# A change to a kernel

A Trainium2 kernel in Tile. Each change is traced through the code before it is run; then its result is given, and at the end why.

## The inputs

From the reference program:

~~~python
D_MODEL = 1024
BATCH = 1
SEQ = 256
DEPTH = 2
HEAD_DIM = 64
HEADS_PER_GROUP = 8
DILATION_GROUPS = ((128, 1), (512, 4), (2048, 16))
N_GROUPS = len(DILATION_GROUPS)
N_ATTN_HEADS = N_GROUPS * HEADS_PER_GROUP
QKV_WIDTH = N_ATTN_HEADS * HEAD_DIM
ATTN_OUT = HEADS_PER_GROUP * HEAD_DIM
CONV_WIDTH = D_MODEL
CONV_K = 3
D_FF = ((8 * D_MODEL // 3) + 127) // 128 * 128
IN_WIDTH = 3 * QKV_WIDTH + 3 * CONV_WIDTH + 2 * D_MODEL
NUM_BUCKETS = 32
MAX_DISTANCE = 2048
BLOCK = 128
N_SUB = 3
EPS = 1e-6
NEG_INF = -1e30
DEPTH_2 = 1
CHUNK = 64
N_HEADS = 16
N_KV_HEADS = 4
WINDOW = 128
WINDOW_CHUNKS = WINDOW // CHUNK
N_BUCKETS = 32
MAX_DISTANCE_2 = 128
LRU_WIDTH = D_MODEL
LRU_BLOCKS = 16
LRU_BLOCK = LRU_WIDTH // LRU_BLOCKS
CONV_WIDTH_2 = 4
LRU_C = 8.0
D_FF_2 = 2816
RMS_EPS = 1e-6
Q_W = N_HEADS * HEAD_DIM
KV_W = N_KV_HEADS * HEAD_DIM
IN_W = Q_W + 2 * KV_W + 2 * LRU_WIDTH
N_BRANCHES = 2
NEG_INF_2 = -1e30
_drawn_inputs = setup_inputs
def setup_inputs(seed=0):
    out = dict(first_inputs(seed))
    for name, value in second_inputs(seed + 1).items():
        if name != "x":
            out[name + "_2"] = value
    return out
def setup_inputs(seed=0):
    import zlib
    import numpy as np
    out = dict(_drawn_inputs(seed))
    spreads = {}
    factors = {'rg_a_b_2': 4.374, 'attn_sinks_2': 8.0, 'ffn2_post_g_2': 3.552}
    for name, (base, spread) in spreads.items():
        noise = np.random.default_rng([zlib.crc32(name.encode()), seed]).standard_normal(out[name].shape)
        drawn = base * np.exp(spread * noise) if base else spread * noise
        out[name] = __import__('jax').numpy.asarray(drawn.astype(out[name].dtype))
    for name, factor in factors.items():
        out[name] = (out[name] * factor).astype(out[name].dtype)
    return out
~~~

## The kernel

This version passes the check below. Parts that the changes do not touch are left out, as marked.

~~~python
from contextlib import ExitStack
import concourse.bass as bass
import concourse.tile as tile
from concourse import mybir
from concourse._compat import with_exitstack
from concourse.masks import make_identity
F32 = mybir.dt.float32
F32R = mybir.dt.float32r
AF = mybir.ActivationFunctionType
ALU = mybir.AluOpType
AX = mybir.AxisListType
D = 1024
S = 256
DFF = 2816
NF = DFF // 128
EPS = 1e-6
NEG = -1e30
NBUF_RAW = 3
NBUF_W = 5
LEAD = NBUF_W - 1
N_SPECIAL = 12
PCOL = {}
_n = 0
for _name, _w in [
    ("ada_b", 144), ("norm_g", 48), ("final_g", 8), ("conv_w", 48),
    ("pre0", 8), ("pre1", 8), ("pre2", 8), ("post0", 8), ("post1", 8), ("post2", 8),
    ("conv_w_2", 32), ("conv_b_2", 8), ("rg_a_b", 8), ("rg_x_b", 8), ("lam", 8),
    ("b_gate", 16), ("sinks", 16),
]:
    PCOL[_name] = (_n, _n + _w)
    _n += _w
NPAR = _n
TABLE = (0, 0, 1, 2, 3)
def strip_cols(g):
    return slice(256 * g, 256 * g + (256 if g < 4 else 384))
def _ffn_order(i):
    o = []
    for f in range(4 if i == 0 else 0, NF):
        o += [("g", i, f), ("u", i, f)]
    return o + [("d", i, j) for j in range(NF)]
def _mix1_order(l):
    o = [("in", l, 60 + i) for i in range(16)]
    for p in range(4):
        if p % 2 == 0:
            o += [("v", l, g, p // 2, half) for g in range(3) for half in range(2)]
        o += [("in", l, 12 + 4 * g + p) for g in range(3)]
        o += [("in", l, 4 * g + p) for g in range(3)]
    for i in range(8):
        o += [("in", l, 44 + i), ("in", l, 52 + i), ("in", l, 36 + i)]
    o += [("ao", l, i) for i in range(4)]
    o += [("co", l, i) for i in range(8)]
    o += [("wo", l, i) for i in range(8)]
    return o
MIX2_SECOND = [(w[0], int(w[1])) for w in
               "x0 g0 x1 g1 x2 x3 g2 x4 x5 g3 r0 x6 x7 g4 g5 g6 r1 g7".split()]
def _mix2_order():
    o = [("in2", 20 + i) for i in range(8)]
    for kind, i in MIX2_SECOND:
        o.append({"x": ("in2", 12 + i), "g": ("gt", 8 + i), "r": ("rg", i)}[kind])
    o += [("v2", 0), ("v2", 1), ("in2", 8), ("in2", 9)]
    o += [("in2", i) for i in range(8)] + [("gt", i) for i in range(8)]
    o += [("ao2", i) for i in range(8)]
    o += [("lo", i) for i in range(8)]
    o += [("wo2", i) for i in range(8)]
    return o
def _start_order():
    o = []
    for k in range(8):
        o += [("a", 0, 8 + k), ("a", 0, k), ("s", k)]
    return o
def weight_order():
    subs = [(l, s) for l in range(2) for s in range(3)]
    main, ends, extra, busy = [], [], [], set()
    for i, (l, s) in enumerate(subs):
        part = _mix1_order(l) if s == 1 else _ffn_order(2 * l + s // 2)
        ends.append(len(main) + len(part) - (8 if s == 1 else NF))
        busy.update(range(len(main) - 2, len(main) + 14))
        if s == 1:
            busy.update(range(ends[-1] - 9, ends[-1] + 8))
        main += part
        kinds = [(l, s, 2)]
        if i + 1 < len(subs):
            kinds += [(*subs[i + 1], 1), (*subs[i + 1], 0)]
        mods = [[("a", kl, ks * 24 + kind * 8 + j) for j in range(8)] for kl, ks, kind in kinds]
        if i == 0:
            mods = [[t for pair in zip(*mods[:2]) for t in pair], mods[2]]
        extra.append(sum(mods, []))
    at = {}
    free = range(2, ends[0] + NF - 6)
    for j, t in enumerate(extra[0]):
        at.setdefault(free[j * len(free) // len(extra[0])], []).append(t)
    free = [p for p in range(ends[0] + NF, ends[-1] - 6) if p not in busy]
    todo, credit = sum(extra[1:], []), 0.0
    for n, p in enumerate(free):
        due, rate = -(len(sum(extra[1:], [])) - len(todo)), 0.0
        for end, part in zip(ends[1:], extra[1:]):
            due += len(part)
            left = sum(1 for q in free[n:] if q < end - 6)
            if due > 0:
                rate = max(rate, due / left)
        credit += rate
        while todo and credit > 0.999:
            at.setdefault(p, []).append(todo.pop(0))
            credit -= 1.0
    assert not todo
    out = _start_order()
    for i, m in enumerate(main):
        out += [m] + at.get(i, [])
    return out + _ffn_order(4) + _mix2_order() + _ffn_order(5)
@with_exitstack
def tile_two_blocks(ctx: ExitStack, tc: tile.TileContext, wts, xT, cvec, par, tabs, onehot, smask, out):
    nc = tc.nc
    ctx.enter_context(tc.manual_schedule())
    order = weight_order()
    one = ctx.enter_context(tc.tile_pool(name="one", bufs=1))
    rawp = ctx.enter_context(tc.tile_pool(name="rawp", bufs=NBUF_RAW))
    wp = ctx.enter_context(tc.tile_pool(name="wp", bufs=NBUF_W))
    tp = ctx.enter_context(tc.tile_pool(name="tp", bufs=2))
    dramp = ctx.enter_context(tc.tile_pool(name="dramp", bufs=1, space=bass.MemoryType.DRAM))
    psp = ctx.enter_context(tc.tile_pool(name="psp", bufs=1, space=bass.MemoryType.PSUM))
    uid = [0]
    def name(s):
        uid[0] += 1
        return f"{s}_{uid[0]}"
    banks = [list(range(8)), []]
    def psum(label="x"):
        ring = banks[label == "at"]
        ring.append(ring.pop(0))
        return psp.tile([128, 512], F32, tag=f"ps{ring[-1]}", name=name(f"ps_{label}"))
    def divide_banks(n):
        every = banks[0] + banks[1]
        banks[:] = [every[:8 - n], every[8 - n:]]
    def temp(tag, cols=S, bufs=2, dt=F32):
        bufs = 9 if tag == "w" else bufs
        return tp.tile([128, cols], dt, tag=tag, name=name(tag), bufs=bufs)
    x = one.tile([128, 8, S], F32, tag="x", name="x")
    prm = one.tile([128, NPAR], F32, tag="prm", name="prm")
    cs = one.tile([128, D], F32, tag="cs", name="cs")
    modr = one.tile([128, 144], F32, tag="modr", name="modr")
    eff = one.tile([128, 144], F32, tag="eff", name="eff")
    ident = one.tile([128, 128], F32, tag="ident", name="ident")
    ones = one.tile([128, 128], F32, tag="ones", name="ones")
    epst = one.tile([128, 1], F32, tag="epst", name="epst")
    a6 = one.tile([128, 8], F32, tag="a6", name="a6")
    pg = one.tile([128, 24], F32, tag="pg", name="pg")
    spc = one.tile([128, 8], F32, tag="spc", name="spc")
    pga = one.tile([128, 16], F32, tag="pga", name="pga")
    nsink = one.tile([128, 16], F32, tag="nsink", name="nsink")
    hb = one.tile([128, 16], F32, tag="hb", name="hb")
    junk = one.tile([128, 1], F32, tag="junk", name="junk")
    U = [one.tile([128, 3 + S], F32, tag=f"U{i}", name=f"U{i}") for i in range(3)]
    strips = dramp.tile([48, 384], F32, tag="strips", name="strips")
    def P(n, i=None, w=1):
        a, b = PCOL[n]
        return prm[:, a:b] if i is None else prm[:, a + i:a + i + w]
    def blocks(t, n=S):
        return t.rearrange("p (k n) -> p k n", n=n)
    AREA = {"D0": 16, "D1": 18, "D2": 16, "D3": 13, "D4": 8, "D5": 16, "S0": 8}
    def area(tag, cols, dt=F32):
        assert cols <= AREA[tag] * S
        return one.tile([128, cols], dt, tag=tag, name=name(tag))
    V, A = nc.vector, nc.scalar
    def f32(ap):
        return ap.bitcast(F32)
    pending = []
    def later(f):
        pending.append(f)
    def slot():
        now, pending[:] = pending[:], []
        for f in now:
            f()
    def flush():
        while pending:
            slot()
    def split(hi, lo, src):
        A.activation(hi, src, AF.Copy)
        later(lambda: V.tensor_tensor(lo, src, f32(hi), op=ALU.subtract))
    class Stream:
        def __init__(self):
            self.raw, self.ready, self.free = {}, {}, []
            self.dma = self.done = self.pos = 0
            self.late = None
        def load(self):
            if 2 * self.dma < len(order):
                t = rawp.tile([128, 2048], F32, tag="raw", name=f"raw{self.dma}")
                nc.sync.dma_start(t, wts[self.dma])
                self.raw[self.dma] = t
                self.dma += 1
        def prep(self):
            i = self.done
            src = self.raw[i // 2][:, (i % 2) * 1024:(i % 2 + 1) * 1024]
            key = order[i]
            if key[0] == "a":
                col = key[1] * 72 + key[2]
                self.finish()
                V.scalar_tensor_tensor(src, src, 1.0, cs, op0=ALU.mult, op1=ALU.mult,
                                       accum_out=modr[:, col:col + 1])
                if key[1] == 0 and key[2] < 48 and key[2] // 8 != 5:
                    self.modulate(0, key[2] // 24, key[2] % 24 // 8, key[2] % 8, 1)
                elif key[2] % 8 == 7:
                    self.modulate(key[1], key[2] // 24, key[2] % 24 // 8, 0, 8)
            else:
                hi = wp.tile([128, 1024], F32R, tag="whi", name=f"whi{i}")
                lo = wp.tile([128, 1024], F32R, tag="wlo", name=f"wlo{i}")
                A.activation(hi, src, AF.Copy)
                self.ready[i] = (hi, lo)
                self.finish()
                self.late = (i, hi, lo, src)
            self.done += 1
            if i % 2 == 1 or self.done == len(order):
                self.free.append(i // 2)
            while self.free and (self.late is None or self.late[0] // 2 != self.free[0]):
                self.raw.pop(self.free.pop(0))
                self.load()
        def finish(self):
            if self.late is not None:
                _, hi, lo, src = self.late
                V.tensor_tensor(lo, src, f32(hi), op=ALU.subtract)
                self.late = None
        def modulate(self, l, sub, kind, j, w):
            c = l * 72 + sub * 24 + kind * 8 + j
            e = eff[:, c:c + w]
            V.tensor_tensor(e, modr[:, c:c + w], P("ada_b", c, w), op=ALU.add)
            if kind == 1:
                V.scalar_tensor_tensor(e, e, 1.0, P("norm_g", (l * 3 + sub) * 8 + j, w), op0=ALU.add, op1=ALU.mult)
            if kind == 2 and sub != 1:
                V.tensor_scalar(e, e, 0.5, None, op0=ALU.mult)
        def next(self, key):
            while order[self.pos][0] == "a":
                self.pos += 1
            assert order[self.pos] == key, (order[self.pos], key)
            i = self.pos
            lead = LEAD if i >= START else 0
            while self.done < len(order):
                j = self.done
                n = sum(1 for q in range(i + 1, j + 1) if order[q][0] != "a")
                if j > i and (n > lead or lead == 0):
                    break
                self.prep()
            if self.late is not None and self.late[0] == i:
                self.finish()
            self.pos += 1
            hi, lo = self.ready.pop(i)
            return hi.rearrange("p (k n) -> p k n", n=128), lo.rearrange("p (k n) -> p k n", n=128)
    START = len(_start_order())
    ws = Stream()
    hooks = []
    def run_hooks():
        if hooks:
            try:
                next(hooks[0])
            except StopIteration:
                hooks.pop(0)
    def drain_hooks():
        while hooks:
            run_hooks()
    held = {}
    def mm(key, nk, n, src, last=None):
        slot()
        xh, xl, cols = src[:3]
        ps = psum("".join(map(str, key)) + f"n{n}")
        def product(k, w, wl, xh=xh, xl=xl, cols=cols, o=0, done=True):
            a, b = ps[:, o:o + cols], ps[:, o:o + S]
            nc.tensor.matmul(a, w, xh[:, k, :cols], start=k == 0, stop=False)
            nc.tensor.matmul(b, w, xl[:, k, :S], start=False, stop=False)
            nc.tensor.matmul(a, wl, xh[:, k, :cols], start=False, stop=k == nk - 1)
        ws_, rest = [], []
        for k in range(nk):
            b = n * nk + k
            kk = key + (b // 8,)
            if b % 8 == 0 or kk not in held:
                held.clear()
                held[kk] = ws.next(kk)
            hi, lo = held[kk]
            w = hi[:, b % 8], lo[:, b % 8]
            ws_.append(w)
            if last is not None and k == nk - 1:
                rest.append(lambda: product(nk - 1, *ws_[-1]))
            else:
                product(k, *w)
        if last is not None:
            for f in last:
                f()
            if not last:
                last += rest
                run_hooks()
                return ps
            for f in rest:
                f()
        if len(src) > 3:
            if src[5] is not None:
                src[5]()
            for k in range(nk):
                product(k, *ws_[k], src[3], src[4], S, S)
        run_hooks()
        return ps
    class Norm:
        pass
    cur = Norm()
    def rstd_of(acc, tag):
        ps = psum()
        nc.tensor.matmul(ps[:, :S], ones, acc, start=True, stop=True)
        r0, v, t = temp("w"), temp("w"), temp("w")
        r = temp(tag, bufs=1)
        A.activation(r0, ps[:, :S], AF.Abs_reciprocal_sqrt, bias=epst, scale=1.0 / D)
        V.tensor_scalar(v, ps[:, :S], 1.0 / D, EPS, op0=ALU.mult, op1=ALU.add)
        V.tensor_tensor(t, r0, r0, op=ALU.mult)
        V.scalar_tensor_tensor(t, t, -0.5, v, op0=ALU.mult, op1=ALU.mult)
        V.scalar_tensor_tensor(r, t, 1.5, r0, op0=ALU.add, op1=ALU.mult)
        return r
    def preload_root():
        A.activation(junk, epst, AF.Abs_reciprocal_sqrt)
    def square_sum(acc, src, n, scale=None):
        kw = {} if scale is None else {"scale": scale}
        if n == 0:
            A.activation(acc, src, AF.Square, **kw)
            return
        sq = temp("w")
        A.activation(sq, src, AF.Square, **kw)
        later(lambda: V.tensor_tensor(acc, acc, sq, op=ALU.add))
    def enter_start(gain, shift, final=None, by_block=False):
        nonlocal cur
        cur = Norm()
        cur.gain, cur.shift, cur.final = gain, shift, final
        cur.special = 18 if by_block else N_SPECIAL
        cur.double, cur.rstd, cur.waiting = None, None, []
        cur.cols = S + 2 if shift is not None else S
        cur.acc = temp("acc", bufs=1)
        if final is not None:
            cur.acc2 = temp("acc2", bufs=1)
        cur.XH = blocks(one.tile([128, 8 * (S + 2)], F32R, tag="XH", name=name("XH")), S + 2)
        cur.XL = blocks(area("S0", 2048, F32R))
    def enter_shift(n, w):
        sh = cur.shift[:, n:n + w]
        V.tensor_copy(cur.XH[:, n:n + w, S], sh)
        V.tensor_tensor(cur.XH[:, n:n + w, S + 1], sh, f32(cur.XH[:, n:n + w, S]), op=ALU.subtract)
    def enter_block(n, sums=True):
        A.activation(cur.XH[:, n, :S], x[:, n], AF.Copy, scale=cur.gain[:, n:n + 1])
        c = cur
        later(lambda: V.scalar_tensor_tensor(c.XL[:, n], x[:, n], c.gain[:, n:n + 1], f32(c.XH[:, n, :S]),
                                             op0=ALU.mult, op1=ALU.subtract))
        if sums:
            enter_sums(n)
    def enter_sums(n):
        square_sum(cur.acc, x[:, n], n)
        if cur.final is not None:
            square_sum(cur.acc2, x[:, n], n, cur.final[:, n:n + 1])
    def bc(r, n=2):
        return r[:, None, :].to_broadcast([128, n, S])
    def norm_chain():
# ... lines 351 to 357 left out
        else:
# ... lines 359 to 363 left out
            V.tensor_tensor(a2, t, ps[:, :S], op=ALU.mult)
            r0, v, r2 = temp("w"), temp("w"), temp("w")
            A.activation(r0, a2, AF.Abs_reciprocal_sqrt, bias=epst, scale=1.0 / D)
            V.tensor_scalar(v, a2, 1.0 / D, EPS, op0=ALU.mult, op1=ALU.add)
            V.tensor_tensor(t, r0, r0, op=ALU.mult)
            V.scalar_tensor_tensor(t, t, -0.5, v, op0=ALU.mult, op1=ALU.mult)
            V.scalar_tensor_tensor(r2, t, 1.5, r0, op0=ALU.add, op1=ALU.mult)
            c.rstd = temp("rstd", bufs=1)
            V.tensor_tensor(c.rstd, r2, c.rx, op=ALU.mult)
# ... lines 373 to 375 left out
        for n in range(8):
# ... lines 377 to 383 left out
            else:
                split(c.HH[:, n], c.HL[:, n], z)
            yield
        if c.final is not None:
# ... lines 388 to 390 left out
    def when_normed(f):
        if cur.rstd is None:
            cur.waiting.append(f)
        else:
            f()
    def source(i):
        if cur.double and i < 2:
            return (*cur.double, cur.middle if i == 0 else None)
        if i < cur.special:
            return (cur.XH, cur.XL, cur.cols)
        return (cur.HH, cur.HL, S)
# ... lines 402 to 476 left out
    def ffn(i, leave):
# ... lines 478 to 481 left out
        class Act:
            def __init__(self, first):
                self.at = st[first:first + NF]
            def __getitem__(self, idx):
                t, k = self.at[idx[1]]
                return t[:, k, idx[2]] if len(idx) > 2 else t[:, k]
        AH, AL = Act(0), Act(NF)
        def evacuate(f, pgt, put):
# ... lines 490 to 493 left out
            def product():
                a = temp("w")
                if bv is None:
                    V.tensor_tensor(a, v, sl, op=ALU.mult)
                else:
                    V.scalar_tensor_tensor(a, v, bv, sl, op0=ALU.add, op1=ALU.mult)
                split(AH[:, f], AL[:, f], a)
            later(product)
        if i == 0:
# ... lines 503 to 521 left out
        def f(n, ps):
            if n == 0:
                enter_start(*nxt)
            to = temp("w") if restore else x[:, n]
            V.scalar_tensor_tensor(to, ps[:, :S], gate[:, n:n + 1], x[:, n], op0=ALU.mult, op1=ALU.add)
            if restore:
                A.activation(x[:, n].rearrange("p (t b) -> p b t", b=2), to.rearrange("p (b t) -> p b t", b=2), AF.Copy)
            enter_block(n)
            if n == 6:
                preload_root()
            if n == 7 and cur.shift is not None:
                enter_shift(0, 8)
# ... lines 534 to 536 left out
        def finish(r, after):
            for m in range(0, 8, 2):
                fm, xm = st["f"][:, m:m + 2], x[:, m:m + 2]
                V.tensor_tensor(fm, fm, bc(r), op=ALU.mult)
                V.tensor_tensor(xm, xm, fm, op=ALU.add)
                after(m)
# ... lines 543 to 546 left out
            def after(m):
                for j in range(m, m + 2):
                    A.activation(c.XH[:, j, :S], x[:, j], AF.Copy, scale=c.gain[:, j:j + 1])
                for f in held_back:
                    f()
                held_back[:] = [lambda j=j: V.scalar_tensor_tensor(
                    c.XL[:, j], x[:, j], c.gain[:, j:j + 1], f32(c.XH[:, j, :S]),
                    op0=ALU.mult, op1=ALU.subtract) for j in range(m, m + 2)]
                for j in range(m, m + 2):
                    enter_sums(j)
# ... lines 557 to 587 left out
    def softmax_rows(lg, nm, rb):
        n = len(lg)
        sm = temp("sm", 4, 3)
        for e in range(n):
            A.activation(lg[e], lg[e], AF.Exp, bias=nm[:, e:e + 1], scale=-1.0, accum_out=sm[:, e:e + 1])
        V.reciprocal(sm[:, :n], sm[:, :n])
        V.tensor_copy(rb.rearrange("p (e d) -> p e d", d=64), sm[:, :n, None].to_broadcast([128, n, 64]))
    def transposes(pairs, dst, rb=None):
        n = len(pairs)
        pairs = pairs + ([rb[:, :128], rb[:, 128:]] if rb is not None else [])
        for c in range(0, len(pairs), 4):
            part = pairs[c:c + 4]
            ps = psum("at")
# ... lines 601 to 605 left out
        if rb is not None:
            R = temp("R", S)
# ... lines 608 to 610 left out
    def finish_heads(po, R, oh, ol):
        o = temp("w")
        pv = po.rearrange("p (tb e t) -> p e tb t", tb=2, e=2)
        for e in range(2):
            h = slice(64 * e, 64 * e + 64)
            V.tensor_tensor(reverse(o[h]), pv[h, e],
                            R[h].rearrange("p (tb t) -> p tb t", tb=2), op=ALU.mult)
        later(lambda: split(oh, ol, o))
    def reverse(ap):
        return ap.rearrange("p (b t) -> p b t", b=2)[:, :, ::-1]
    def put_queries(hi, lo, y):
        h3, l3 = (a.rearrange("p (b t) -> p b t", b=2) for a in (hi, lo))
        A.activation(h3, reverse(y), AF.Copy, scale=0.125)
        later(lambda: V.scalar_tensor_tensor(l3, reverse(y), 0.125, f32(h3), op0=ALU.mult, op1=ALU.subtract))
    def project_out(key, M, leave):
        src = (M[:, 0], M[:, 1], S)
        last = []
        for i, ps in enumerate([mm(key, 8, i, src, last) for i in range(2)]):
            leave(i, ps)
        for i in range(2, 8):
            leave(i, mm(key, 8, i, src))
    def mixer1(l, leave):
        SG = area("D5", 4096).rearrange("p (j k n) -> p j k n", j=2, n=S)
# ... lines 634 to 641 left out
        hs = (cur.HH, cur.HL, S)
        r1 = area("D1", 4608, F32R)
        KP = [r1[:, j * 1536:(j + 1) * 1536].rearrange("p (g e s) -> p g e s", g=3, e=2) for j in range(2)]
        Qv = r1[:, 3072:].rearrange("p (j g s) -> p j g s", j=2, g=3)
        f2 = area("D2", 4096)
        VV = [f2[:, j * 1536:(j + 1) * 1536].rearrange("p (b g n) -> p b g n", b=2, g=3) for j in range(2)]
        f3 = area("D3", 2056)
        B = f3[:, :1032].rearrange("p (e n) -> p e n", e=2)
        PTS = f2[:, 3072:], area("D4", 1024)
        OT = area("S0", 2048, F32R).rearrange("p (j k n) -> p j k n", j=2, k=4)
# ... lines 652 to 654 left out
        def load_bias(p):
            for e in range(2):
                src = strips[2 * p + e, 0:1]
                nc.gpsimd.dma_start(B[:, e].rearrange("p (k c) -> p k c", c=129), bass.AP(
                    tensor=src.tensor, offset=src.offset, ap=[[1, 128], [8 * 384, 4], [1, 129]]))
        def bias(tb, e):
            b = B[:, e]
            kinds = b.rearrange("p (k c) -> p k c", c=129)
            near = (b[:, 1:257].rearrange("p (k c) -> p k c", c=128)[:, ::-1], kinds[:, :2, :128])[tb]
            return near, kinds[:, 2:, :128]
        def attend(p):
            flush()
            LGS = [t.rearrange("p (e n) -> p e n", e=2) for t in (temp("ht", 1024, 1), f3[:, 1032:])]
# ... lines 668 to 694 left out
            for tb in range(2):
                R = transposes([LGS[tb][:, e, c * 128:c * 128 + 128] for c in range(4) for e in range(2)],
# ... lines 697 to 708 left out
        load_bias(0)
        divide_banks(4)
        for p in range(4):
            if p % 2 == 0:
                for g in range(3):
                    direct_v([("v", l, g, p // 2, half) for half in range(2)], [VV[p // 2][:, b, g] for b in range(2)])
            for g in range(3):
                y = mm(("in", l), 8, 12 + 4 * g + p, hs)[:, :S]
                for e in range(2):
                    h = slice(64 * e, 64 * e + 64)
                    split(KP[0][h, g, e], KP[1][h, g, e], y[h])
            for g in range(3):
                y = mm(("in", l), 8, 4 * g + p, hs)[:, :S]
# ... lines 722 to 724 left out
        for i in range(8):
# ... lines 726 to 740 left out
            if i == 0:
                Z = area("D1", 4096, F32R).rearrange("p (j k n) -> p j k n", j=2, n=S)
            split(Z[:, 0, i], Z[:, 1, i], y)
        drain_hooks()
        for i in range(8):
            ps = mm(("ao", l), 4, i, (OT[:, 0], OT[:, 1], S))
            V.tensor_tensor(SG[:, 1, i], ps[:, :S], SG[:, 1, i], op=ALU.mult)
        divide_banks(0)
        M = area("D0", 4096, F32R).rearrange("p (j k n) -> p j k n", j=2, n=S)
        for i in range(8):
            ps = mm(("co", l), 8, i, (Z[:, 0], Z[:, 1], S))
            V.tensor_tensor(SG[:, 0, i], ps[:, :S], SG[:, 0, i], op=ALU.mult)
            V.tensor_tensor(SG[:, 0, i], SG[:, 0, i], SG[:, 1, i], op=ALU.add)
            split(M[:, 0, i], M[:, 1, i], SG[:, 0, i])
        project_out(("wo", l), M, leave)
    def direct_v(keys, dst):
        ps = [psum() for _ in range(2)]
        for half, key in enumerate(keys):
            slot()
            hi, lo = (w.rearrange("p k n -> p (k n)").rearrange("p (k n) -> p k n", n=256) for w in ws.next(key))
            for b in range(2):
                c = slice(b * 128, b * 128 + 128)
                for k in range(4):
                    kk = half * 4 + k
                    o = ps[b][:, :256]
                    nc.tensor.matmul(o, cur.HH[:, kk, c], hi[:, k], start=kk == 0, stop=False)
                    nc.tensor.matmul(o, cur.HL[:, kk, c], hi[:, k], start=False, stop=False)
                    nc.tensor.matmul(o, cur.HH[:, kk, c], lo[:, k], start=False, stop=kk == 7)
            run_hooks()
        A.activation(dst[0], ps[0][:, :256], AF.Copy)
        A.activation(dst[1], ps[1][:, :256], AF.Copy)
    def mixer2(leave):
        xg = area("D5", 4096)
        XCt, Gt = xg[:, :2048], xg[:, 2048:]
        XC, G = blocks(XCt), blocks(Gt)
        XCR = area("D1", 4096, F32R).rearrange("p (j k n) -> p j k n", j=2, n=S)
        hooks.append(norm_chain())
        T1 = blocks(area("D4", 2048))
        f2 = area("D2", 4096)
        Rw, Iw = f2[:, :2048], f2[:, 2048:]
        R, I = blocks(Rw), blocks(Iw)
        def recurrence_gates(j):
            flush()
            hi, lo = ws.next(("rg", j))
            out = [psum("rg") for _ in range(4)]
            for i, ps in zip(range(4 * j, 4 * j + 4), out):
                for z in range(2):
                    o, w = ps[:, z * S:(z + 1) * S], i % 4 * 2 + z
                    nc.tensor.matmul(o, hi[:, w], XCR[:, 0, i], start=True, stop=False)
                    nc.tensor.matmul(o, hi[:, w], XCR[:, 1, i], start=False, stop=False)
                    nc.tensor.matmul(o, lo[:, w], XCR[:, 0, i], start=False, stop=True)
            def evacuate():
                for i, ps in zip(range(4 * j, 4 * j + 4), out):
                    A.activation(R[:, i], ps[:, :S], AF.Sigmoid, bias=P("rg_a_b", i))
                    A.activation(I[:, i], ps[:, S:], AF.Sigmoid, bias=P("rg_x_b", i))
                    A.activation(R[:, i], R[:, i], AF.Tanh, scale=spc[:, i:i + 1])
                    yield
            return evacuate()
        def recurrence_input(i, ps, j):
            y = XC[:, i]
            u = front(ps, j)[0]
            def taps():
                A.activation(y, u, AF.Identity, scale=P("conv_w_2", 24 + i), bias=P("conv_b_2", i))
                later(lambda: tap(1))
            def tap(j):
                V.scalar_tensor_tensor(y[:, j:], u[:, :S - j], P("conv_w_2", 24 - 8 * j + i), y[:, j:],
                                       op0=ALU.mult, op1=ALU.add)
                if j < 3:
                    tap(j + 1)
                else:
                    split(XCR[:, 0, i], XCR[:, 1, i], y)
            later(taps)
        for i in range(8):
            ps = mm(("in2",), 8, 20 + i, source(i))
            when_normed(lambda ps=ps, i=i: front(ps, i, G[:, i]))
        j = 8
        for kind, i in MIX2_SECOND:
            if kind == "r":
                hooks.append(recurrence_gates(i))
                continue
            if kind == "x":
                recurrence_input(i, mm(("in2",), 8, 12 + i, source(j)), j)
            else:
                y, _ = front(mm(("gt",), 8, 8 + i, source(j)), j)
                A.activation(T1[:, i], y, AF.Tanh, bias=hb[:, 8 + i:9 + i], scale=0.5)
            j += 1
        gates = hooks.pop()
        hs = (cur.HH, cur.HL, S)
        f3 = area("D3", 3076)
        VV = f3[:, :512].rearrange("p (b n) -> p b n", b=2)
        r1 = area("D1", 3584, F32R)
        KP = r1[:, :2048].rearrange("p (j b e s) -> p j b e s", j=2, b=2, e=2)
        QR = [r1[:, 2048 + 512 * j:2560 + 512 * j].rearrange("p (j s) -> p j s", j=2) for j in range(3)]
        BI = [f3[:, 512 + 512 * j:1024 + 512 * j].rearrange("p (e s) -> p e s", e=2) for j in range(2)]
        LGS = [[[f3[:, 1536 + 129 * e:1665 + 129 * e] for e in range(2)],
                [f3[:, 1794 + 257 * e:2051 + 257 * e] for e in range(2)]],
               [[U[0][:, 129 * e:129 * e + 129] for e in range(2)], [U[1 + e][:, :257] for e in range(2)]]]
        ptz = f3[:, 2308:2820], f3[:, 2820:3076]
        OH = blocks(area("S0", 2048, F32R))
        OL = blocks(one.tile([128, 2048], F32R, tag="XH", name=name("OL")))
        nc.gpsimd.memset(f32(KP[64:128, :, :, 0]), 0.0)
        nc.gpsimd.memset(f32(KP[0:64, :, :, 1]), 0.0)
        def heads(i):
            return (i, 4 + i) if i < 4 else (4 + i, 8 + i)
        for b in BI:
            nc.gpsimd.memset(b[64:128, :, 192:256], NEG)
            nc.gpsimd.memset(b[0:64, :, 0:64], NEG)
        def load_bias(i):
            for half in range(2):
                h, c = slice(64 * half, 64 * half + 64), 64 - 64 * half
                src = strips[32 + heads(i)[0], 64:65]
                nc.gpsimd.dma_start(BI[i % 2][h, :, c:c + 192], bass.AP(
                    tensor=src.tensor, offset=src.offset, ap=[[1, 64], [4 * 384, 2], [1, 192]]))
        def load_sink(i):
            for tb in range(2):
                for e, h in enumerate(heads(i)):
                    nc.gpsimd.tensor_copy(LGS[i % 2][tb][e][:, 128 * (tb + 1):], nsink[:, h:h + 1])
        def attend(i):
            B = BI[i % 2]
            j = i // 4
            Q = QR[i % 3]
            lgs = LGS[i % 2]
            rb = temp("rb", 256)
            outs = []
            for tb in range(2):
                ns = 128 * (tb + 1)
                q = slice(tb * 128, tb * 128 + 128)
                ps = psum("at")
                o = ps[:, :2 * ns].rearrange("p (e s) -> p e s", e=2)
                ph, plo = KP[:, 0, j, :, :ns], KP[:, 1, j, :, :ns]
                nc.tensor.matmul(o, Q[:, 0, q], ph, start=True, stop=False)
                nc.tensor.matmul(o, Q[:, 1, q], ph, start=False, stop=False)
                nc.tensor.matmul(o, Q[:, 0, q], plo, start=False, stop=True)
                outs.append(o)
            yield
            mx = temp("mx", 6, 3)
            for tb in range(2):
                ns = 128 * (tb + 1)
                for e, h in enumerate(heads(i)):
                    V.tensor_tensor_reduce(lgs[tb][e][:, :ns], outs[tb][:, e], B[:, e, S - ns:], -1.0,
                                           nsink[:, h:h + 1], ALU.add, ALU.min, mx[:, 2 * tb + e:2 * tb + e + 1])
            softmax_rows([lgs[tb][e] for tb in range(2) for e in range(2)], mx[:, :4], rb)
            del ps, o, outs
            if i + 2 < 8:
                load_sink(i + 2)
                load_bias(i + 2)
            yield
            transposes([lgs[tb][e][:, :128] for tb in range(2) for e in range(2)], ptz[0])
            R = transposes([lgs[1][e][:, 128:256] for e in range(2)], ptz[1], rb)
            yield
            po = psum("at")
            vc = slice(j * 128, j * 128 + 128)
            nc.tensor.matmul(po[:, :256], VV[:, 0, vc], ptz[0][:, :256], start=True, stop=True)
            nc.tensor.matmul(po[:, 256:], VV[:, 0, vc], ptz[0][:, 256:], start=True, stop=False)
            nc.tensor.matmul(po[:, 256:], VV[:, 1, vc], ptz[1], start=False, stop=True)
            finish_heads(po, R, OH[:, i], OL[:, i])
        for i in range(2):
            load_sink(i)
            load_bias(i)
        def recurrence():
            half = [slice(m, m + 1024) for m in (0, 1024)]
            parts = [slice(m, m + 512) for m in range(0, 2048, 512)]
            yield from gates
            ds = [temp("ht", 1024, 1), one.tile([128, 1024], F32, tag="cs", name="cs2")]
            for c, d in zip(half, ds):
                V.tensor_scalar(d, Rw[:, c], -1.0, 1.0, op0=ALU.mult, op1=ALU.add)
                V.tensor_tensor(Iw[:, c], Iw[:, c], XCt[:, c], op=ALU.mult)
                A.activation(XCt[:, c], d, AF.Abs_reciprocal_sqrt)
            yield
            for c in half:
                V.tensor_tensor(XCt[:, c], XCt[:, c], XCt[:, c], op=ALU.mult)
            yield
            for m, c in enumerate(parts):
                d = ds[m // 2][:, m % 2 * 512:m % 2 * 512 + 512]
                V.tensor_tensor(d, d, XCt[:, c], op=ALU.mult)
                V.scalar_tensor_tensor(d, d, 2.0, XCt[:, c], op0=ALU.subtract, op1=ALU.mult)
                yield
                V.scalar_tensor_tensor(XCt[:, c], Rw[:, c], 2.0, d, op0=ALU.mult, op1=ALU.mult)
                V.tensor_scalar(Rw[:, c], XCt[:, c], -1.0, 1.0, op0=ALU.mult, op1=ALU.add)
                V.scalar_tensor_tensor(XCt[:, c], Rw[:, c], 1.0, XCt[:, c], op0=ALU.add, op1=ALU.mult)
                yield
            while not last_softmax:
                yield
            A.activation(XCt, XCt, AF.Sqrt)
            A.activation(Gt, Gt, AF.Gelu_apprx_tanh)
            yield
            for m, c in enumerate(parts):
                V.tensor_tensor(Iw[:, c], Iw[:, c], XCt[:, c], op=ALU.mult)
                for i in range(2 * m, 2 * m + 2):
                    b = slice(i * S, i * S + S)
                    V.tensor_tensor_scan(XCt[:, b], Rw[:, b], Iw[:, b], 0.0, op0=ALU.mult, op1=ALU.add)
                V.tensor_tensor(XCt[:, c], XCt[:, c], Gt[:, c], op=ALU.mult)
                yield
        side = recurrence()
        live, last_softmax = [], []
        def both():
            for n in range(-4, 16):
                for i in (n - 4, n - 2, n - 3, n - 2):
                    if 0 <= i < 8:
                        next(live[i], None)
                if n == 10:
                    last_softmax.append(True)
                next(side, None)
                yield
        divide_banks(5)
        hooks.append(both())
        direct_v([("v2", 0), ("v2", 1)], [VV[:, b] for b in range(2)])
        for c in range(2):
            y = mm(("in2",), 8, 8 + c, hs)[:, :S]
            for e in range(2):
                h = slice(64 * e, 64 * e + 64)
                split(KP[h, 0, c, e], KP[h, 1, c, e], y[h])
        for i in range(8):
            q = QR[i % 3]
            put_queries(q[:, 0], q[:, 1], mm(("in2",), 8, i, hs)[:, :S])
            live.append(attend(i))
        T0 = []
        for i in range(8):
            if i % 4 == 0:
                t = temp("ht", 1024, 1) if i == 0 else one.tile([128, 1024], F32, tag="cs", name="cs3")
                T0 += [t[:, j * S:j * S + S] for j in range(4)]
            ps = mm(("gt",), 8, i, hs)
            A.activation(T0[i], ps[:, :S], AF.Tanh, bias=hb[:, i:i + 1], scale=0.5)
        for _ in side:
            pass
        hooks.clear()
        Y = area("D1", 4096, F32R).rearrange("p (j k n) -> p j k n", j=2, n=S)
        for i in range(8):
            ps = mm(("ao2",), 8, i, (OH, OL, S))
            V.scalar_tensor_tensor(T1[:, i], T1[:, i], 1.0, ps[:, :S], op0=ALU.add, op1=ALU.mult)
            if i % 2 == 0:
                split(Y[:, 0, i:i + 2], Y[:, 1, i:i + 2], XC[:, i:i + 2])
        divide_banks(0)
        M = area("D0", 4096, F32R).rearrange("p (j k n) -> p j k n", j=2, n=S)
        for i in range(8):
            ps = mm(("lo",), 8, i, (Y[:, 0], Y[:, 1], S))
            V.scalar_tensor_tensor(T0[i], T0[i], 1.0, ps[:, :S], op0=ALU.add, op1=ALU.mult)
            V.tensor_tensor(T0[i], T0[i], T1[:, i], op=ALU.add)
            A.activation(M[:, 0, i], T0[i], AF.Copy, scale=0.5)
            later(lambda i=i: V.scalar_tensor_tensor(
                M[:, 1, i], T0[i], 0.5, f32(M[:, 0, i]), op0=ALU.mult, op1=ALU.subtract))
        project_out(("wo2",), M, leave)
    nc.sync.dma_start(cs, cvec.to_broadcast([128, D]))
    nc.sync.dma_start(prm, par)
    ws.load()
    nc.sync.dma_start(x, xT)
    for _ in range(NBUF_RAW - 1):
        ws.load()
    nc.gpsimd.memset(ones, 1.0)
    nc.gpsimd.memset(epst, EPS)
    A.activation(cs, cs, AF.Silu)
    make_identity(nc, ident)
    for u in U:
        nc.gpsimd.memset(u[:, :3], 0.0)
    c4 = area("D4", 1920)
    oh = c4[:, :1408]
    tb_ = c4[:, 1408:].rearrange("p (g n) -> p g n", g=4)
    d5 = area("D5", 2432)
    mk, st = d5[:8, :1024], d5[:, 1024:]
    nc.gpsimd.dma_start(oh, onehot)
    nc.gpsimd.dma_start(tb_, tabs)
    nc.gpsimd.dma_start(mk, smask)
    def col(l, s, kind):
        c = l * 72 + s * 24 + kind * 8
        return eff[:, c:c + 8]
    subs = [(l, s) for l in range(2) for s in range(3)]
    entries = [(col(l, s, 1), col(l, s, 0)) for l, s in subs]
    entries += [(a6, None, P("final_g")), (P("pre1"), None), (P("pre2"), None), None]
    enter_start(*entries[0], by_block=True)
    for i, (l, s) in enumerate(subs):
        lv = leave_first(col(l, s, 2), entries[i + 1], i == len(subs) - 1)
        if s == 1:
            mixer1(l, lv)
        else:
            ffn(2 * l + s // 2, lv)
    ffn(4, leave_second(pg[:, 0:8], entries[7], pga[:, 0:8], "D0"))
    mixer2(leave_second(pg[:, 8:16], entries[8], pga[:, 8:16], "D1"))
    ffn(5, leave_second(pg[:, 16:24], None))
def _bucket_first(dist):
    import numpy as np
    d = np.maximum(dist, 1).astype(np.float32)
    large = 16 + (np.log(d / 16) / np.log(2048 / 16) * 16).astype(np.int32)
    return np.where(dist < 16, dist, np.minimum(large, 31)).astype(np.int32)
def _bucket_second(rel):
    import numpy as np
    n = np.abs(rel)
    large = 7 + sum((n >= t).astype(np.int32) for t in (8, 12, 16, 23, 32, 46, 64, 91))
    return np.where(rel > 0, 16, 0) + np.where(n < 8, n, large)
def _strips():
    import numpy as np
    onehot = np.zeros((128, 1408), np.float32)
    smask = np.zeros((8, 1024), np.float32)
    i = np.arange(256)
    for g, (odd, window, dil) in enumerate(((1, 128, 1), (0, 128, 1), (0, 512, 4), (0, 2048, 16))):
        dist, c = 2 * (127 - i) + odd, strip_cols(g)
        ok = (dist >= 0) & (dist <= window) & (dist % dil == 0)
        onehot[:, c][_bucket_first(np.maximum(dist, 0)), i] = 1.0
        smask[:, c][:, ~ok] = NEG
    i = np.arange(384)
    onehot[:, strip_cols(4)][_bucket_second(i - 255), i] = 1.0
    return onehot, smask
def pack(inp):
    import numpy as np
    order = weight_order()
    wts = np.zeros(((len(order) + 1) // 2, 128, 2, 1024), np.float32)
    f = {k: np.asarray(v) for k, v in inp.items()}
    hp = []
    for i in range(8):
        hp += [i, 4 + i] if i < 4 else [4 + i, 8 + i]
    rows = np.concatenate([np.arange(64) + 64 * h for h in hp])
    in2 = f["w_in_2"][0]
    in2 = np.concatenate([in2[:, :1024][:, rows], in2[:, 1024:]], axis=1)
    mats = {}
    for l in range(2):
        for s in range(2):
            i = 2 * l + s
            mats["g", i], mats["u", i], mats["d", i] = (f[n][l, s] for n in ("ffn_w_gate", "ffn_w_up", "ffn_w_down"))
        mats["in", l], mats["co", l], mats["ao", l], mats["wo", l] = (
            f[n][l] for n in ("w_in", "w_conv_out", "w_attn_out", "w_o"))
    for j in range(2):
        i = 4 + j
        mats["g", i], mats["u", i], mats["d", i] = (f[f"ffn{j + 1}_w{n}_2"][0] for n in (1, 3, 2))
    mats["in2",] = in2
    mats["gt",], mats["lo",], mats["wo2",] = f["w_gate_2"][0], f["w_lru_out_2"][0], f["w_o_2"][0]
    mats["ao2",] = f["w_attn_out_2"][0][rows]
    for t, key in enumerate(order):
        dst = wts[t // 2, :, t % 2]
        kind = key[0]
        if kind == "a":
            _, l, j = key
            dst[:] = f["ada_w"][l][:, j * 128:(j + 1) * 128].T
        elif kind == "s":
            k = slice(key[1] * 128, key[1] * 128 + 128)
            for q in range(8):
                dst[:, q * 128:(q + 1) * 128] = mats["gu"[q % 2], 0][k, q // 2 * 128:q // 2 * 128 + 128]
        elif kind in ("v", "v2"):
            if kind == "v":
                _, l, g, p, half = key
                w, c = f["w_in"][l], (24 + 4 * g + 2 * p) * 128
            else:
                w, c, half = in2, 1280, key[1]
            dst.reshape(128, 4, 256)[:] = w[half * 512:(half + 1) * 512, c:c + 256].reshape(4, 128, 256).transpose(1, 0, 2)
        elif kind == "rg":
            d4 = dst.reshape(128, 4, 2, 128)
            for q in range(4):
                i = key[1] * 4 + q
                for z, n in enumerate(("rg_a_w_2", "rg_x_w_2")):
                    for e in range(2):
                        d4[64 * e:64 * e + 64, q, z, 64 * e:64 * e + 64] = f[n][0, 2 * i + e]
        else:
            w, j = mats[key[:-1]], key[-1]
            nk = w.shape[0] // 128
            d3 = dst.reshape(128, 8, 128)
            if nk == 8:
                d3[:] = w[:, j * 128:(j + 1) * 128].reshape(8, 128, 128).transpose(1, 0, 2)
            else:
                for q in range(8):
                    n, k = divmod(j * 8 + q, nk)
                    d3[:, q] = w[k * 128:(k + 1) * 128, n * 128:(n + 1) * 128]
    par = np.zeros((128, NPAR), np.float32)
    def put(name, v):
        a, b = PCOL[name]
        par[:, a:b] = v.reshape(-1, 128).T
    for n in ("ada_b", "norm_g", "final_g", "conv_w", "conv_w_2", "conv_b_2"):
        put(n, f[n])
    put("rg_a_b", f["rg_a_b_2"])
    put("rg_x_b", f["rg_x_b_2"])
    put("lam", f["lru_lambda_2"])
    put("b_gate", f["b_gate_2"])
    for j, n in enumerate(("ffn1", "mix", "ffn2")):
        put(f"pre{j}", f[f"{n}_pre_g_2"])
        put(f"post{j}", f[f"{n}_post_g_2"])
    a, b = PCOL["sinks"]
    par[:, a:b] = f["attn_sinks_2"]
    tabs = np.zeros((128, 4, 128), np.float32)
    for g in range(3):
        tabs[:32, g, :8] = f["rel_bias"][:, g * 8:(g + 1) * 8]
    tabs[:32, 3, :16] = f["rel_bias_2"]
    onehot, smask = _strips()
    x = np.concatenate([f["x"][0, 0::2], f["x"][0, 1::2]])
    xT = np.ascontiguousarray(x.T.reshape(8, 128, S).transpose(1, 0, 2))
    return [wts.reshape(-1, 128, 2048), xT, np.ascontiguousarray(f["c"]), par, tabs, onehot, smask]
def kernel(**inputs):
    import numpy as np
    import concourse.bacc as bacc
    from concourse.bass_utils import run_bass_kernel_spmd
    packed = pack(inputs)
    names = ["wts", "xT", "cvec", "par", "tabs", "onehot", "smask"]
    nc = bacc.Bacc("TRN2", target_bir_lowering=False, num_devices=1)
    args = [nc.dram_tensor(n, a.shape, F32, kind="ExternalInput").ap() for n, a in zip(names, packed)]
    args.append(nc.dram_tensor("out", (128, 8, S), F32, kind="ExternalOutput").ap())
    with tile.TileContext(nc) as tc:
        tile_two_blocks(tc, *args)
# ... lines 1134 to 1137 left out
~~~

## The check

Each version is built for the chip and then run in the instruction-level simulator with its race detector on. The run must end, and the outputs must be finite and agree with the reference within bounds. A version can fail by a data race, a semaphore race, a deadlock, NaN or inf, wrong values, a read of memory that it has not written, or a refusal by the build. The simulator fills memory that was never written with NaN and refuses most reads of bytes that still belong to an earlier tile. Tile gives a tile its slot at its first write; tiles of one tag take their slots in the order in which the code first writes them, while other ready work may be reordered; a deadlock over slots is found when the kernel is built.

## Change 1, to the kernel above

~~~diff
--- before.py
+++ after.py
@@ -52,7 +52,7 @@
     o += [("wo", l, i) for i in range(8)]
     return o
 MIX2_SECOND = [(w[0], int(w[1])) for w in
-               "x0 g0 x1 g1 x2 x3 g2 x4 x5 g3 r0 x6 x7 g4 g5 g6 r1 g7".split()]
+               "x0 g0 x1 x2 x3 g1 x4 x5 g2 r0 g3 x6 x7 g4 g5 r1 g6 g7".split()]
 def _mix2_order():
     o = [("in2", 20 + i) for i in range(8)]
     for kind, i in MIX2_SECOND:
@@ -128,8 +128,9 @@
         ring.append(ring.pop(0))
         return psp.tile([128, 512], F32, tag=f"ps{ring[-1]}", name=name(f"ps_{label}"))
     def divide_banks(n):
-        every = banks[0] + banks[1]
-        banks[:] = [every[:8 - n], every[8 - n:]]
+        work, own = banks
+        k = n - len(own)
+        banks[:] = [work[k:], own + work[:k]] if k > 0 else [own[:-k] + work, own[-k:]]
     def temp(tag, cols=S, bufs=2, dt=F32):
         bufs = 9 if tag == "w" else bufs
         return tp.tile([128, cols], dt, tag=tag, name=name(tag), bufs=bufs)
@@ -940,6 +941,7 @@
                         next(live[i], None)
                 if n == 10:
                     last_softmax.append(True)
+                    divide_banks(3)
                 next(side, None)
                 yield
         divide_banks(5)
~~~

### Trace

1. The diff, hunk by hunk.
- `MIX2_SECOND` is reordered. It drives the packing and stream order in `_mix2_order`, the loop in `mixer2`, the index `j`, the places of r0 and r1, and so the ring of tags ps0 to ps7.
- `divide_banks` now moves banks from the head of one ring to the other and keeps the order of use, instead of cutting `banks[0] + banks[1]` at `8 - n`.
- `both()` calls `divide_banks(3)` at n == 10, shrinking the "at" ring from 5 to 3.

2. Do stream and loop still agree? Both read the same list, and `pack` calls `weight_order()`. `assert order[self.pos] == key` therefore holds. Each x0..x7 and g0..g7 still occurs once.

3. Does r0 or r1 read XCR too early? r0 needs x0..x3 and comes after x5; r1 needs x4..x7 and comes after x7. `recurrence_gates` begins with `flush()`, which runs taps, tap and both halves of the split. That closes it.

4. x1, x2, x3 now run back to back. x1's `taps` run in the slot of x2, and its `tap(1)` chain in the slot that opens x3, before x3's own result exists. At most two inputs wait at once, as with x2 x3 before. `front` is left out, so where u lives is not known.

5. Gate hooks by hand. r0 comes after 8 + 9 = 17 `mm` calls. `norm_chain` is partly left out, but the products just before r0 read HH, so its blocks must be written by then. After r0 come g3 x6 x7 g4 g5: four calls evacuate r0's four tiles, and the fifth meets StopIteration and pops it. Its ring banks are p..p+3, the five mm calls take p+4..p+7 and p, and p was evacuated after g3. This is sound.

6. r1 then takes four banks, o0 to o3. After it come g6 and g7, where formerly only g7 followed. The hook runs twice: o0 is evacuated after g6, o1 after g7. `gates = hooks.pop()` keeps the generator with o2 and o3 unread. The ring is [e0, e1, o0, o1, o2, o3, g6, g7], oldest first.

7. `divide_banks(5)` with own empty: k = 5, so work = `work[5:]` = [o3, g6, g7] and "at" = [e0, e1, o0, o1, o2]. Under the old cut the work ring was the three oldest banks, and the gate banks went to "at". Question: is o3 read out before the work ring reuses it?

8. Next comes `direct_v([("v2", 0), ("v2", 1)], ...)`. `ps = [psum() for _ in range(2)]` takes o3 first, then g6's bank. Half 0 issues `nc.tensor.matmul(o, cur.HH[:, kk, c], hi[:, k], start=kk == 0, ...)` into ps[0], the bank of o3. Only afterwards does `run_hooks()` run. Trip n = -4 has no attend index, and `next(side, None)` enters `yield from gates`, which evacuates o2. o3 is evacuated at n = -3, after half 1.

9. Can PE simply wait until that evacuation? The pool has bufs=1, so the first write of ps[0] needs the old tile's release, which depends on all its accessors, including the Sigmoid reads of o3. These stand on ScalarE, behind the weight preparation of half 1.

10. That preparation: `ws.next(("v2", 1))` prepares the weight four ahead, through `A.activation(hi, src, AF.Copy)`. The "whi" tag has `NBUF_W = 5`, and the weight five after ("v2", 0) takes its slot. The copy waits for half 0's matmuls on ("v2", 0). Those wait for o3's release, and o3's Sigmoids wait behind the copy on ScalarE; the Trainium skill's PSUM page gives ScalarE a strict FIFO queue. `manual_schedule` keeps the written order. The cycle closes: PE on ScalarE, ScalarE on PE.

11. Could a different ring state avoid it? gates1 gets at most two calls before the pop, so o3 is unread whatever `norm_chain` did. A `psum` call inside the unseen `front` would shift the ring, but nothing printed suggests one.

12. The remaining `divide_banks` calls. mixer1: n = 4 gives 4 and 4; n = 0 gives k = -4, so `own[:4] + work` and an empty list. `divide_banks(3)` from 5 gives k = -2: two of the oldest "at" banks go to the head of work. The final `divide_banks(0)` returns 3. Every call keeps eight banks. These raise nothing that comes earlier.

13. Weighing. The reorder and the hook counts are consistent. The head-first division hands `direct_v` the bank of the last r1 gate tile while its reads still lie ahead in ScalarE's order. The cycle does not depend on timing and concerns slots, so the build should find it as a deadlock.

Verdict before the run: it deadlocks (chance of passing: 6 in 100).

### Result

The version deadlocked.

~~~text
DeadlockException: Deadlock detected!
Tile ps_x_1344_20229 (needed by I-20237, InstMatmult from kernel.py::767) is waiting for a slot of tag 'ps0' of pool 'psp' (bufs=1); all of that tag's slots are held by ps_rg_1337_20114.
Tile whi697_20264 (needed by I-20266, InstActivation from kernel.py::206) is waiting for a slot of tag 'whi' of pool 'wp' (bufs=5); all of that tag's slots are held by whi692_20075, whi693_20107, whi694_20140, whi695_20175, whi696_20231.
Tile raw351_20302 (needed by I-20303, InstDMACopy from kernel.py::187) is waiting for a slot of tag 'raw' of pool 'rawp' (bufs=3); all of that tag's slots are held by raw348_20079, raw349_20144, raw350_20235.
If the tiles on a line above must be live at the same time, raise bufs= for their tag or give some of them another tag.
  line 1134, in kernel: with tile.TileContext(nc) as tc:
~~~

## Trying a fix

Steps 7 to 10 found it: ps_x_1344 is `direct_v`'s first tile, ps_rg_1337 (tag ps0) is o3, and whi697 waits on whi692 to whi696. The place of `r1` sets it off. A repair must keep all four gate banks out of the three-bank work ring.

~~~diff
--- before.py
+++ after.py
@@ -53,5 +53,5 @@
     return o
 MIX2_SECOND = [(w[0], int(w[1])) for w in
-               "x0 g0 x1 x2 x3 g1 x4 x5 g2 r0 g3 x6 x7 g4 g5 r1 g6 g7".split()]
+               "x0 g0 x1 x2 x3 g1 x4 x5 g2 r0 g3 x6 x7 g4 r1 g5 g6 g7".split()]
 def _mix2_order():
     o = [("in2", 20 + i) for i in range(8)]
~~~

Oldest first, the ring becomes [g4, o0, o1, o2, o3, g5, g6, g7], so the head five go to "at" and `direct_v` gets g5 and g6, already read. r1 reuses r0's banks, all evacuated after g3, x6, x7 and g4. The call of g5 pops the first hook, so o2 and o3 still pass to `side`, before "at" uses their banks. The shrink to 3 at n == 10 remains a hidden risk, but its two oldest banks are likely read by then. Chance of passing: 88 in 100.

The patched version passed the check.

The run confirms that the patch cures the fault for the check; it was not run on a chip. "The place of `r1` sets it off" is false: the new `divide_banks` does, since the old place gives work o2, o3, g7. "Must keep all four gate banks out" is too strong: o0 and o1 were read before `direct_v`. `r1` moves one call earlier; `divide_banks` stays sensitive to the list. The hook counts rest partly on left-out lines.

## Why change 1 failed

The deciding rule comes from the message: a tile waits for its tag's holder, with one slot per bank. Under `manual_schedule` it turns into a deadlock when the holder's remaining reads stand behind an instruction that itself waits for the new tile's user.

Before the change, the cut at `8 - n` gave work the three oldest banks, g4, g5 and g6. All of r1's banks went to "at", whose first request comes at n = 2, after o2 and o3 are read.

On a chip. The build stops while the instructions are being ordered, so no program exists and nothing reaches a chip.

The trace in hindsight. Steps 6 to 10 decided it. Step 4 has a false sentence, "At most two inputs wait at once": after x3 there are three, x1's `lo` subtraction, x2's `tap(1)` and x3's `taps`; the first no longer needs PSUM. The other counts hold: 17 calls before r0, two evacuations before the pop, the ring, and the weight five after ("v2", 0). Step 11 rested on the left-out `front`; counting the `name()` calls from r1's last tile to `direct_v`'s first settles that o3 is the bank. Step 5 rested on the unseen part of `norm_chain`, and step 10 assumed that `manual_schedule` keeps written order, which the reported cycle supports. The patched version shows that the new division passes once work holds g5, g6, g7.

To carry over. When a ring of one-slot PSUM tags is re-divided while a paused generator still owes reads of its newest tiles, list the ring oldest first and check whether the next user gets a bank that is still to be read. If it does, a deadlock follows when, in an order that `manual_schedule` fixes, the owed reads stand, on their engine, behind an instruction that waits on that user.
